# A change to a kernel

A Trainium2 kernel in raw Bass. Each change is traced through the code before it is run; then its result is given, and at the end why.

## The inputs

From the reference program:

~~~python
D_MODEL = 1024
BATCH = 1
SEQ = 1024
DEPTH = 2
DEC_BATCH = 8
DEC_SEQ = 8
PAST_LEN = 1024
PAGE_SIZE = 128
H_A = 4
DH_A = D_MODEL // 8
W_A = H_A * DH_A
CHUNK_A = 64
DH = 64
ROT_DIM = DH // 4
ROPE_THETA = 500000.0
BLK = 128
DIL_WINDOWS = (128, 512, 2048)
DIL_RATES = (1, 4, 16)
N_DIL = 3
H_B = D_MODEL // (2 * DH)
W_B = H_B * DH
H_C = D_MODEL // DH
KV_C = 2
WIN_C = 128
D_FF = 4 * D_MODEL
N_AB = (DEPTH + 1) // 2
N_C = DEPTH // 2
ALPHA = (2.0 * DEPTH) ** 0.25
BETA = (8.0 * DEPTH) ** -0.25
LN_EPS = 1e-5
IN_AB = 4 * W_A + 2 * H_A + 3 * N_DIL * W_B
OUT_AB = W_A + W_B
IN_C = (H_C + 2 * KV_C) * DH
OUT_C = H_C * DH
kernel_name = 'hybrid_mlstm_dilated_swa_decoder_step'
_drawn_inputs = setup_inputs
def setup_inputs(seed: int = 0) -> dict:
    key = jax.random.key(seed)
    ks = jax.random.split(key, 24)
    def nrm(k, shape, scale):
        return jax.random.normal(k, shape, jnp.float32) * scale
    b_gate = jnp.concatenate([nrm(ks[10], (N_AB, H_A), 0.1),
                              jnp.linspace(3.0, 6.0, H_A, dtype=jnp.float32)[None, :] + nrm(ks[11], (N_AB, H_A), 0.1)], axis=-1)
    return {
        'x_prompt': nrm(ks[0], (BATCH, SEQ, D_MODEL), 1.0),
        'x_sample': nrm(ks[1], (DEC_BATCH, DEC_SEQ, D_MODEL), 1.0),
        'state_mlstm_C': nrm(ks[2], (N_AB, DEC_BATCH, H_A, DH_A, DH_A), DH_A ** -0.5),
        'state_mlstm_n': nrm(ks[3], (N_AB, DEC_BATCH, H_A, DH_A), 0.5),
        'state_mlstm_m': nrm(ks[4], (N_AB, DEC_BATCH, H_A), 1.0),
        'cache_dil1_kv': nrm(ks[5], (N_AB, DEC_BATCH, min(DIL_WINDOWS[0], PAST_LEN), 2, H_B, DH), 1.0),
        'cache_dil2_kv': nrm(ks[6], (N_AB, DEC_BATCH, min(DIL_WINDOWS[1], PAST_LEN), 2, H_B, DH), 1.0),
        'cache_dil3_kv': nrm(ks[7], (N_AB, DEC_BATCH, min(DIL_WINDOWS[2], PAST_LEN), 2, H_B, DH), 1.0),
        'cache_swa_kv': nrm(ks[8], (N_C, DEC_BATCH, min(WIN_C, PAST_LEN), 2, KV_C, DH), 1.0),
        'w_in_ab': nrm(ks[9], (N_AB, D_MODEL, IN_AB), D_MODEL ** -0.5),
        'b_gate_ab': b_gate,
        'w_out_ab': nrm(ks[12], (N_AB, OUT_AB, D_MODEL), BETA * OUT_AB ** -0.5),
        'w_in_c': nrm(ks[13], (N_C, D_MODEL, IN_C), D_MODEL ** -0.5),
        'sinks_c': nrm(ks[14], (N_C, H_C), 0.5),
        'w_out_c': nrm(ks[15], (N_C, OUT_C, D_MODEL), BETA * OUT_C ** -0.5),
        'ln1_g': 1.0 + nrm(ks[16], (DEPTH, D_MODEL), 0.05),
        'ln1_b': nrm(ks[17], (DEPTH, D_MODEL), 0.02),
        'ln2_g': 1.0 + nrm(ks[18], (DEPTH, D_MODEL), 0.05),
        'ln2_b': nrm(ks[19], (DEPTH, D_MODEL), 0.02),
        'w_up': nrm(ks[20], (DEPTH, D_MODEL, D_FF), D_MODEL ** -0.5),
        'w_down': nrm(ks[21], (DEPTH, D_FF, D_MODEL), BETA * D_FF ** -0.5),
    }
def setup_inputs(seed=0):
    import zlib
    import numpy as np
    out = dict(_drawn_inputs(seed))
    spreads = {}
    factors = {'sinks_c': 8.0}
    for name, (base, spread) in spreads.items():
        noise = np.random.default_rng([zlib.crc32(name.encode()), seed]).standard_normal(out[name].shape)
        drawn = base * np.exp(spread * noise) if base else spread * noise
        out[name] = __import__('jax').numpy.asarray(drawn.astype(out[name].dtype))
    for name, factor in factors.items():
        out[name] = (out[name] * factor).astype(out[name].dtype)
    return out
~~~

## The kernel

This version passes the check below. Parts that the changes do not touch are left out, as marked.

~~~python
from contextlib import ExitStack
import numpy as np
import concourse.bass as bass
from concourse import mybir
F32 = mybir.dt.float32
F32R = mybir.dt.float32r
ALU = mybir.AluOpType
ACT = mybir.ActivationFunctionType
AX = mybir.AxisListType
P = 128
D = 1024
KT = D // P
SEQ = 1024
NT = SEQ // P
BD, TD = 8, 8
NS = BD * TD
# ... lines 17 to 19 left out
HB, DH = 8, 64
WB = HB * DH
NG = 3
# ... lines 23 to 30 left out
SCALE = DH ** -0.5
NEG = -1e30
# ... lines 33 to 60 left out
    sel = np.zeros((P, HA * P))
# ... lines 62 to 91 left out
    at, cols = {}, 0
# ... lines 93 to 98 left out
class Count:
    def __init__(self, sem, per=1, credit=0, pre=0):
        self.sem, self.per, self.credit, self.pre = sem, per, credit, pre
    def done(self, n, c=0, back=0):
        return n * self.per + (self.credit + self.pre + c + 1 - back)
def hold(eng):
    eng.nop(nofuse=True)
# ... lines 106 to 156 left out
    cst = env["cst"]
    ident = cst("ident")
    with ExitStack() as ctx:
        def sb(nm, shape):
            return ctx.enter_context(nc.sbuf_tensor(f"{name}_{nm}", shape, F32))
        def ps(nm):
            return ctx.enter_context(nc.psum_tensor(f"{name}_{nm}", [P, 512], F32))
        def sem(nm):
            return env["sems"].enter_context(nc.semaphore(f"{name}_{nm}"))
# ... lines 166 to 170 left out
        kT = [sb(f"kT{i}", [P, UT, P]) for i in range(2)]
        VW = ZW - QW - KW
        vb = [sb(f"vb{i}", [P, VW]) for i in range(2)]
        prob = sb("prob", [P, H, NK])
        pT = sb("pT", [P, PAIRS, 4 if prev else 2, P])
        osb = [sb(f"o{i}", [P, H * DH + 2 * H]) for i in range(2)]
        nmx = sb("nmx", [P, H])
# ... lines 178 to 183 left out
            rden = sb("rden", [P, H])
        mask_odd = cst(cfg["mask"])
        ps_z = [ps(f"ps_z{i}") for i in range(2)]
        ps_t = [ps(f"ps_t{i}") for i in range(2)]
        ps_s = [ps(f"ps_s{i}") for i in range(2)]
        ps_o = [ps(f"ps_o{i}") for i in range(H * DH // 512)]
# ... lines 190 to 194 left out
        t_full = Count(sem("t_full"), U, pre=2)
        t_free = Count(sem("t_free"), U, pre=2, credit=2)
        z_full = Count(sem("z_full"), NCH)
        z_free = Count(sem("z_free"), NCH, credit=2)
        s_full = Count(sem("s_full"), PAIRS)
        s_free = Count(sem("s_free"), PAIRS, credit=2)
        max_ready = Count(sem("max_ready"), H // 4)
# ... lines 202 to 206 left out
        o_full = Count(sem("o_full"), 1, credit=1)
        o_free = Count(sem("o_free"), 1, credit=1)
# ... lines 209 to 401 left out
            def link(ins):
                steps[0] += 1
                ins.then_inc(dve_step, 1)
                dve.wait_ge(dve_step, base[0] + steps[0])
# ... lines 406 to 487 left out
def mlstm(nc, env, cfg):
# ... lines 489 to 491 left out
    W, w_sems, cst = cfg["w"], cfg["w_sems"], env["cst"]
    ident, sel, ones = cst("ident"), cst("sel"), cst("ones")
    KSCALE = DA ** -0.5
    with ExitStack() as ctx:
        def sb(nm, shape):
            return ctx.enter_context(nc.sbuf_tensor(f"m_{nm}", shape, F32))
        def sem(nm):
            return env["sems"].enter_context(nc.semaphore(f"m_{nm}"))
# ... lines 500 to 507 left out
        kT = sb("kT", [P, HA, P])
# ... lines 509 to 514 left out
        cols = sb("cols", [P, P])
# ... lines 516 to 529 left out
        t_full, t_free = Count(sem("t_full"), U, pre=2), Count(sem("t_free"), U, pre=2, credit=2)
        z_full, z_free = Count(sem("z_full"), NCH), Count(sem("z_free"), NCH, credit=2)
        abs_ready, log_ready, z_ready = (Count(sem(s)) for s in ("abs_ready", "log_ready", "z_ready"))
        rows_ready, d_full, s_full = (Count(sem(s)) for s in ("rows_ready", "d_full", "s_full"))
# ... lines 534 to 543 left out
        ps_t = [ps(f"ps_t{i}") for i in range(2)]
        ps_s, ps_d, ps_o, ps_m = ps("ps_s"), ps("ps_d"), ps("ps_o"), ps("ps_m")
        def head(t, h, w=P):
            return t[:, h * w:(h + 1) * w]
        def tbank(par, c):
            return ps_t[(par * U + c) % 2] if c >= 0 else ps_t[c % 2]
        with nc.Block() as block:
# ... lines 551 to 583 left out
            def _(pe):
                def x_transposes(n, c, i_next, par):
                    pe.wait_ge(x_loaded[par], 16 * (i_next + 1))
                    for half in range(2):
                        bank = tbank(par ^ 1, c + half) if c >= 0 else ps_t[half]
# ... lines 589 to 647 left out
            def _(act):
# ... lines 649 to 651 left out
                def x_out(n, c, par):
                    for half in range(2):
                        bank = tbank(par ^ 1, c + half) if c >= 0 else ps_t[half]
# ... lines 655 to 706 left out
            def _(dve):
                steps, base = [0], [0]
                def link(ins):
                    steps[0] += 1
                    ins.then_inc(dve_step, 1)
                    dve.wait_ge(dve_step, base[0] + steps[0])
                def z_out(n, par, chunks):
                    for c in chunks:
                        dve.wait_ge(z_full.sem, z_full.done(n, c))
                        src = ps_z[(par * NCH + c) % 2][:, 0:widths[c]]
# ... lines 717 to 737 left out
                per_pair = 2 * 12
# ... lines 739 to 795 left out
        mlstm_sample(nc, env, cfg, dict(z=z[0], logs=logs[0], qT=qT, kT=kT, sb=sb, sem=sem, ctx=ctx))
def mlstm_sample(nc, env, cfg, m):
    z, logs, qT, kT, sb, sem, ctx = (m[k] for k in ("z", "logs", "qT", "kT", "sb", "sem", "ctx"))
    cst = env["cst"]
    ident, sel, ones, blk = cst("ident"), cst("sel"), cst("ones"), cst("blk")
# ... lines 801 to 808 left out
    cols = sb("s_cols", [NS, P])
# ... lines 810 to 820 left out
    loaded, cleared, stored = sem("s_loaded"), sem("s_cleared"), sem("s_stored")
    qk_full, qk_out, rows_out, scanned, d_full = (sem(f"s_{x}") for x in ("qk_full", "qk_out", "rows_out", "scanned", "d_full"))
    cols_out, ecol_out, il_out, masked, w_out, sw_out = (sem(f"s_{x}") for x in ("cols_out", "ecol_out", "il_out", "masked", "w_out", "sw_out"))
    kw_out, vb_out, qn_out, inter_full, inter_out, n_full = (sem(f"s_{x}") for x in ("kw_out", "vb_out", "qn_out", "inter_full", "inter_out", "n_full"))
    num_out, back_full, sig_out, c_full, c_out, ga_out, nn_out, step = (sem(f"s_{x}") for x in ("num_out", "back_full", "sig_out", "c_full", "c_out", "ga_out", "nn_out", "step"))
    A, B, S, Dm, X, Y, N, M = (ctx.enter_context(nc.psum_tensor(f"m_s_ps{i}", [P, 512], F32)) for i in range(8))
    with nc.Block() as block:
# ... lines 828 to 863 left out
        def _(pe):
# ... lines 865 to 895 left out
            last.then_inc(n_full, 1)
# ... lines 897 to 910 left out
        def _(act):
            act.wait_ge(qk_full, 1)
            nc.scalar.copy(lrow[:, :], B[0:HA, 0:NS])
            nc.scalar.copy(frow[:, :], B[32:32 + HA, 0:NS]).then_inc(rows_out, 1)
            nc.scalar.copy(qT[:, :, 0:NS], A[:, 0:HA * NS].rearrange("p (h t) -> p h t", t=NS))
            nc.scalar.copy(kT[:, :, 0:NS], A[:, HA * NS:2 * HA * NS].rearrange("p (h t) -> p h t", t=NS)).then_inc(qk_out, 1)
            nc.scalar.activation(sig[:, :], z[0:NS, 3 * WA:4 * WA], ACT.Exp, scale=-1.0).then_inc(sig_out, 1)
            act.wait_ge(d_full, 1)
            nc.scalar.copy(cols[:, :], X[0:NS, 0:P]).then_inc(cols_out, 1)
            nc.scalar.activation(il[:, :], M[:, 0:HA * BD], ACT.Exp).then_inc(il_out, 1)
# ... lines 921 to 923 left out
            nc.scalar.activation(ecol[:, 2 * HA:3 * HA], cols[:, 96:96 + HA], ACT.Exp).then_inc(ecol_out, 1)
# ... lines 925 to 929 left out
            nc.scalar.copy(inter[:, :, 0:NS], Y[:, 0:HA * NS].rearrange("p (h t) -> p h t", t=NS)).then_inc(inter_out, 1)
            act.wait_ge(n_full, 1)
            nc.scalar.copy(num_in[:, :], N[0:NS, :]).then_inc(num_out, 1)
        @block.vector
        def _(dve):
            count = [0]
            def link(ins):
                count[0] += 1
                ins.then_inc(step, 1)
                dve.wait_ge(step, count[0])
            def by_seq(t):
                return t.rearrange("p (b t) -> p b t", t=TD)
            dve.wait_ge(loaded, 16 * (HA + 5))
# ... lines 943 to 954 left out
            dve.tensor_tensor(by_seq(rows[32:32 + HA, 0:NS]), by_seq(urow[:, :]), end.broadcast_to([HA, BD, TD]), ALU.add)
            dve.tensor_tensor(by_seq(rows[96:96 + HA, 0:NS]), by_seq(rrow[:, :]),
                              m0[:, :].rearrange("h (b o) -> h b o", o=1).broadcast_to([HA, BD, TD]), ALU.add)
            link(dve.tensor_tensor(ial[:, :].rearrange("h (b o) -> h b o", o=1), end, m0[:, :].rearrange("h (b o) -> h b o", o=1), ALU.add))
            dve.tensor_tensor(ild[:, :, :], ident[0:HA, 0:HA].rearrange("h (g o) -> h g o", o=1).broadcast_to([HA, HA, BD]),
                              ial[:, :].rearrange("h (o b) -> h o b", o=1).broadcast_to([HA, HA, BD]), ALU.mult)\
                .then_inc(scanned, 1)
            dve.wait_ge(d_full, 1)
            dve.tensor_tensor(wt[:, :, :], Dm[0:NS, 0:HA * NS].rearrange("p (h t) -> p h t", t=NS),
                              cst("m_sampleT")[0:NS, :].rearrange("p (o t) -> p o t", o=1).broadcast_to([NS, HA, NS]),
# ... lines 965 to 969 left out
            for h in range(HA):
                last = dve.tensor_tensor(by_seq(qn[:, h, :]), by_seq(qT[:, h, 0:NS]),
                                         n0[:, h, :].rearrange("p (b o) -> p b o", o=1).broadcast_to([P, BD, TD]), ALU.mult)
# ... lines 973 to 975 left out
            link(dve.reciprocal(sig[:, :], sig[:, :]))
# ... lines 977 to 985 left out
            dve.reciprocal(nq[:, 2 * HA:3 * HA], nq[:, 0:HA])
            for h in range(HA):
                c = slice(h * P, (h + 1) * P)
                last = dve.scalar_tensor_tensor(out=num[:, c], in0=A[0:NS, c], scalar=ecol[:, 2 * HA + h:2 * HA + h + 1],
                                                in1=num_in[:, c], op0=ALU.mult, op1=ALU.add)
            link(last)
            for h in range(HA):
                c = slice(h * P, (h + 1) * P)
                last = dve.scalar_tensor_tensor(out=ga[:, c], in0=num[:, c], scalar=nq[:, 2 * HA + h:2 * HA + h + 1],
                                                in1=sig[:, c], op0=ALU.mult, op1=ALU.mult)
            last.then_inc(ga_out, 1)
            dve.wait_ge(il_out, 1)
            for u in range(2 * HA):
                h, half = u // 2, u % 2
                dve.wait_ge(c_full, u + 1)
                for q in range(4):
                    b = 4 * half + q
                    last = dve.scalar_tensor_tensor(out=C0[:, b // 2, b % 2, h, :], in0=C0[:, b // 2, b % 2, h, :],
                                                    scalar=il[:, h * BD + b:h * BD + b + 1],
                                                    in1=(B, X)[u % 2][:, q * DA:(q + 1) * DA], op0=ALU.mult, op1=ALU.add)
                last.then_inc(c_out, 1)
            n_all = n0[:, :, :].rearrange("p h b -> p (h b)")
            link(dve.tensor_tensor(n_all, n_all, il[:, :], ALU.mult))
            dve.tensor_tensor(n_all, n_all, M[:, 64:64 + HA * BD], ALU.add).then_inc(nn_out, 1)
@own_semaphores
def sample_attention(nc, env, cfg):
    cst = env["cst"]
    ident = cst("ident")
    NB = 9
    ROWS = HB * TD
    KEYS = NB * P + NG * TD
    with ExitStack() as ctx:
        def sb(nm, shape):
            return ctx.enter_context(nc.sbuf_tensor(f"s_{nm}", shape, F32))
        def ps(nm):
            return ctx.enter_context(nc.psum_tensor(f"s_{nm}", [P, 512], F32))
        def sem(nm):
            return env["sems"].enter_context(nc.semaphore(f"sa_{nm}"))
        kv = [sb(f"kv{i}", [P, NB, 2 * WB]) for i in range(2)]
        new = [sb(f"new{i}", [TD, 3, NG, WB]) for i in range(2)]
        qk_new = sb("qk_new", [P, 2, NG * 4, TD])
        qblk = sb("qblk", [P, NG, 4, ROWS])
        kT = [sb(f"kT{i}", [P, 4, P]) for i in range(2)]
        prob = sb("prob", [ROWS, KEYS])
        mx = sb("mx", [ROWS, 4])
        nmx = sb("nmx", [ROWS, 1])
        den = sb("den", [ROWS, 1])
# ... lines 1033 to 1054 stand in the diff
                def load(i, par):
# ... lines 1056 to 1074 stand in the diff
                with sp.Fori(0, BD // 2 - 1) as i:
                    for par in range(2):
# ... lines 1077 to 1173 stand in the diff
                def link(ins):
# ... lines 1175 to 1212 stand in the diff
    ident = cst("ident")
    KV, G = KVC * DH, HC // KVC
    KEYS = P + TD
    Q, HB4 = BD * P // 512, 512 // P
    with ExitStack() as ctx:
        def sb(nm, shape):
            return ctx.enter_context(nc.sbuf_tensor(f"w_{nm}", shape, F32))
        def ps(nm):
            return ctx.enter_context(nc.psum_tensor(f"w_{nm}", [P, 512], F32))
        def sem(nm):
            return env["sems"].enter_context(nc.semaphore(f"ws_{nm}"))
        kv = sb("kv", [P, BD, 2 * KV])
        new = sb("new", [NS, (HC + 2 * KVC) * DH])
        qT = sb("qT", [P, BD, HC, TD])
        kT = sb("kT", [P, BD, P])
        knT = sb("knT", [P, NS])
        prob = sb("prob", [P, BD, KEYS])
        pn = sb("pn", [P, BD * (NS + TD)])
        mx, nmx, den, sk = (sb(x, [P, BD]) for x in ("mx", "nmx", "den", "sk"))
        sinkc = sb("sinkc", [P, 1])
        pT = sb("pT", [P, BD, P])
        pnT = sb("pnT", [NS, BD, P])
        ob = sb("ob", [P, BD, DH])
        ps_q, ps_n, ps_sn = ps("ps_q"), ps("ps_n"), ps("ps_sn")
        ps_k = [ps(f"ps_k{i}") for i in range(Q)]
        ps_s = [ps(f"ps_s{i}") for i in range(Q)]
        kv_loaded, new_loaded, sink_loaded, cleared, step, stored = (
            sem(x) for x in ("kv_loaded", "new_loaded", "sink_loaded", "cleared", "step", "stored"))
        q_full, q_out, k_full, k_out, s_full, nmx_ready, e_done, pn_ready, pt_full, pt_out, o_full, ob_ready = (
            sem(x) for x in ("q_full", "q_out", "k_full", "k_out", "s_full", "nmx_ready", "e_done", "pn_ready", "pt_full",
                             "pt_out", "o_full", "ob_ready"))
        def blocks(bank, w=P):
            return bank[:, :].rearrange("p (b w) -> p b w", w=w)
        def seqs(i):
            return slice(i * HB4, (i + 1) * HB4)
        with nc.Block() as block:
            @block.sync
            def _(sp):
                sp.dma_start(new[:, :], cfg["zs"]).then_inc(new_loaded, 16)
                sp.dma_start(kv[:, :, :], cfg["cache"].rearrange("b s x h d -> s b (x h d)")).then_inc(kv_loaded, 16)
                for h in range(HC):
                    sp.dma_start(sinkc[h * TD:(h + 1) * TD, :], cfg["sinks"][:, h:h + 1].to_broadcast([TD, 1])).then_inc(sink_loaded, 16)
                sp.wait_ge(ob_ready, 2 * Q)
                out = cfg["out"].rearrange("(b t) (h d) -> h t b d", t=TD, d=DH)
                for h in range(HC):
                    sp.dma_start(out[h], ob[h * TD:(h + 1) * TD, :, :]).then_inc(stored, 16)
                sp.wait_ge(stored, 16 * HC)
# ... lines 1260 to 1264 left out
            def _(pe):
                pe.wait_ge(new_loaded, 16)
                for j in range(HC // 2):
                    last = pe.transpose(ps_q[:, j * NS:(j + 1) * NS], new[:, j * P:(j + 1) * P], ident[0:NS, 0:NS])
                last.then_inc(q_full, 1)
                pe.transpose(ps_n[:, 0:NS], new[:, HC * DH:HC * DH + KV], ident[0:NS, 0:NS]).then_inc(k_full, 1)
                pe.wait_ge(kv_loaded, 16)
                for b in range(BD):
                    last = pe.transpose(blocks(ps_k[b // HB4])[:, b % HB4, :], kv[:, b, 0:KV], ident)
# ... lines 1274 to 1276 left out
                for b in range(BD):
# ... lines 1278 to 1285 left out
                    last = pe.matmul(blocks(ps_s[b // HB4])[:, b % HB4, :], qt, kT[:, b, :], start=True, stop=True)
                    if b % HB4 == HB4 - 1:
                        last.then_inc(s_full, 1)
                for b in range(BD):
                    pe.wait_ge(e_done, b + 1)
# ... lines 1291 to 1294 left out
                for b in range(BD):
                    bank = (ps_q, ps_n)[b // HB4]
# ... lines 1297 to 1300 left out
                for b in range(BD):
# ... lines 1302 to 1304 left out
                    if b % HB4 == HB4 - 1:
                        last.then_inc(o_full, 1)
            @block.scalar
            def _(act):
                act.wait_ge(k_full, 1)
                nc.scalar.copy(knT[:, :], ps_n[:, 0:NS]).then_inc(k_out, 1)
                for i in range(Q):
                    act.wait_ge(k_full, 2 + i)
                    nc.scalar.copy(kT[:, seqs(i), :], blocks(ps_k[i])).then_inc(k_out, 1)
                act.wait_ge(nmx_ready, 1)
                for b in range(BD):
                    nc.scalar.activation(prob[:, b, :], prob[:, b, :], ACT.Exp, bias=nmx[:, b:b + 1], scale=SCALE,
                                         accum_out=den[:, b:b + 1]).then_inc(e_done, 1)
                nc.scalar.activation(sk[:, :], sk[:, :], ACT.Exp).then_inc(e_done, 1)
                for i in range(Q):
                    act.wait_ge(pt_full, i + 1)
                    nc.scalar.copy(pT[:, seqs(i), :], blocks(ps_k[i])).then_inc(pt_out, 1)
                for i, bank in enumerate((ps_q, ps_n)):
                    act.wait_ge(pt_full, Q + i + 1)
                    nc.scalar.copy(pnT[:, seqs(i), :], bank[0:NS, :].rearrange("p (b w) -> p b w", w=P)).then_inc(pt_out, 1)
            @block.vector
            def _(dve):
                steps = [0]
                def link(ins):
                    steps[0] += 1
                    ins.then_inc(step, 1)
                    dve.wait_ge(step, steps[0])
# ... lines 1332 to 1336 left out
                for a in range(KVC):
                    for two in range(2):
                        src = heads[two * DH:(two + 1) * DH, :, a * G // 2:(a + 1) * G // 2, :]
# ... lines 1340 to 1343 left out
                for i in range(Q):
                    dve.wait_ge(s_full, i + 1)
# ... lines 1346 to 1354 left out
                dve.tensor_tensor(sk[:, :], sinkc[:, :].broadcast_to([P, BD]), mx[:, :], ALU.subtract).then_inc(nmx_ready, 1)
                dve.wait_ge(e_done, BD + 1)
                dve.tensor_copy(pn[:, :].rearrange("p (b w) -> p b w", w=NS + TD)[:, :, 0:TD], prob[:, :, P:KEYS]).then_inc(pn_ready, 1)
                link(dve.tensor_tensor(den[:, :], den[:, :], sk[:, :], ALU.add))
                link(dve.reciprocal(den[:, :], den[:, :]))
                for i in range(Q):
                    dve.wait_ge(o_full, i + 1)
                    for a in range(KVC):
                        rows = slice(a * G * TD, (a + 1) * G * TD)
                        dve.tensor_tensor(ob[rows, seqs(i), :], blocks(ps_s[i])[rows, :, a * DH:(a + 1) * DH],
                                          wide(den[rows, seqs(i)], DH), ALU.mult).then_inc(ob_ready, 1)
def layer_norm(nc, dve, link, t, rows, y, ln_ready, rstd_ready, n, normed, normed_sem):
    for half in range(2):
        last = dve.bn_stats(t["stats"][0:rows, half, :], y[:, half * 512:(half + 1) * 512])
# ... lines 1369 to 1379 left out
LN_LINKS = 6
# ... lines 1381 to 1390 left out
def output_projection(nc, env, name, cfg):
    cst, merge, W = env["cst"], cfg["merge"], cfg["w"]
    ident = cst("ident")
    with ExitStack() as ctx:
        def sb(nm, shape, dt=F32):
            return ctx.enter_context(nc.sbuf_tensor(f"{name}_{nm}", shape, dt))
        def ps(nm):
            return ctx.enter_context(nc.psum_tensor(f"{name}_{nm}", [P, 512], F32))
        def sem(nm):
            return env["sems"].enter_context(nc.semaphore(f"{name}_{nm}"))
# ... lines 1401 to 1412 left out
        ps_t = [ps(f"ps_t{i}") for i in range(2)]
# ... lines 1414 to 1416 left out
        stored = [sem(f"stored{i}") for i in range(2)]
# ... lines 1418 to 1421 left out
        t_full, t_free = Count(sem("t_full"), 2), Count(sem("t_free"), 2, credit=2)
# ... lines 1423 to 1425 left out
        with nc.Block() as block:
            @block.sync
            def _(sp):
                def ahead(t, i, par, pairs):
                    return row_tiles(t[2 * P * pairs:SEQ], 1, i, par)[0]
# ... lines 1431 to 1444 left out
                def store(i, par, n):
                    sp.wait_ge(out_ready.sem, out_ready.done(n))
                    hold(sp)
                    sp.dma_start(row_tiles(cfg["out"][0:SEQ, :], 1, i, par)[0], yn[par][:, :]).then_inc(stored[par], 16)
# ... lines 1449 to 1563 left out
            def _(dve):
                MERGE_LINKS = 7 if merge else 0
                steps, base, per_pair = [0], [0], 2 * (MERGE_LINKS + LN_LINKS + 1)
                def link(ins):
                    steps[0] += 1
                    ins.then_inc(step, 1)
                    dve.wait_ge(step, base[0] + steps[0])
                def merge_tile(n, par, i_n):
# ... lines 1572 to 1574 left out
                    mx = og[par][:, :, WB:WB + HB]
# ... lines 1576 to 1619 left out
                per_pair = before + 2 * LN_LINKS
# ... lines 1621 to 1639 left out
def mlp(nc, env, name, cfg):
    cst = env["cst"]
    ident = cst("ident")
# ... lines 1643 to 1646 left out
    with ExitStack() as ctx:
        def sb(nm, shape, dt=F32):
            return ctx.enter_context(nc.sbuf_tensor(f"{name}_{nm}", shape, dt))
        def ps(nm):
            return ctx.enter_context(nc.psum_tensor(f"{name}_{nm}", [P, 512], F32))
        def sem(nm):
            return env["sems"].enter_context(nc.semaphore(f"{name}_{nm}"))
# ... lines 1654 to 1666 left out
        stored = [sem(f"stored{i}") for i in range(2)]
        up_loaded, dn_loaded = sem("up_loaded"), sem("dn_loaded")
        gb_loaded, step, cleared = sem("gb_loaded"), sem("step"), sem("cleared")
        t_full, t_free, x_split, scaled = sem("t_full"), sem("t_free"), sem("x_split"), sem("scaled")
# ... lines 1671 to 1826 left out
                def link(ins):
                    steps[0] += 1
                    ins.then_inc(step, 1)
                    dve.wait_ge(step, steps[0])
# ... lines 1831 to 1889 left out
        def sem(nm):
            return ctx.enter_context(nc.semaphore(nm))
# ... lines 1892 to 1894 left out
        def cst(nm, DRAM=False):
            c0, w = CONST_AT[nm]
            return (a["const"] if DRAM else consts)[:, c0:c0 + w]
        og = [dram(f"og{g}", (SEQ, SROW)) for g in range(NG)]
        zs = dram("zs", (NS, 3 * NG * WB))
# ... lines 1900 to 1905 left out
        env = {"cst": cst, "sems": ctx, "const_loaded": const_loaded}
        w_sems = {}
        def load_columns(eng, slot, name, ranges, src, chunks=None):
# ... lines 1909 to 1964 left out
                kv_tiles=("last", "odd", "all")[g], kv_rows=kv_rows, spread=spread, store_sample=store_sample,
# ... lines 1966 to 2046 left out
~~~

## The check

Each version is built for the chip and then run in the instruction-level simulator with its race detector on. The run must end, and the outputs must be finite and agree with the reference within bounds. A version can fail by a data race, a semaphore race, a deadlock, NaN or inf, wrong values, a read of memory that it has not written, or a refusal by the build. The simulator fills memory that was never written with NaN and refuses most reads of bytes that still belong to an earlier tile. The race detector takes semaphore waits and drains, with what follows from them, as order. Queue order serves between TensorE's matmuls and transposes, except in the row-tile case below; on another engine it does not order a compute instruction's write after an earlier compute instruction's read, whatever the distance. It also counts as data races, when nothing orders them, two engines on one PSUM bank and 32-partition quadrant, reads included; two matmuls from different row tiles of one tiling mode into one bank and quadrant; and two Pool instructions in which different Q7 cores both read or both write the same 16 partitions, the cores being counted from each operand's start partition. A wait on an engine's compute instruction covers its earlier compute instructions. Most reads of SBUF or PSUM bytes last written under another tensor's name are refused, padding included.

## Change 1, to the kernel above

~~~diff
--- before.py
+++ after.py
@@ -1033,22 +1033,27 @@
         rden = sb("rden", [ROWS, 1])
         pT = sb("pT", [P, NB, ROWS])
         pTn = sb("pTn", [TD, NG, ROWS])
-        sel = sb("sel", [ROWS, HB, DH])
-        ob = [sb(f"ob{i}", [ROWS, DH]) for i in range(2)]
-        ob_raw = sb("ob_raw", [ROWS, DH])
+        rdiag = sb("rdiag", [ROWS, ROWS])
+        oT = sb("oT", [P, 4, BD, TD])
+        ob = sb("ob", [NS, 4, P])
         ps_n = ps("ps_n")
         ps_t = [ps("ps_t0"), ps("ps_t1")]
         ps_s = [ps(f"ps_s{i}") for i in range(3)]
         ps_o = ps("ps_o")
-        loaded = [sem(f"loaded{i}") for i in range(2)]
-        stored = [sem(f"stored{i}") for i in range(2)]
+        loaded = [[sem(f"loaded{g}_{i}") for i in range(2)] for g in range(NG)]
+        AMT = (32, 16, 32)
         TU = NB + 4
-        t_full, t_free = Count(sem("t_full"), TU), Count(sem("t_free"), TU, credit=2)
-        n_full, q_ready, s_full, e_done, o_full, o_free, ob_ready, max_ready = (
-            Count(sem(x)) for x in ("n_full", "q_ready", "s_full", "e_done", "o_full", "o_free", "ob_ready", "max_ready"))
+        NEXT = NB - 1
+        t_full, t_free = Count(sem("t_full"), TU, pre=1), Count(sem("t_free"), TU, credit=2, pre=1)
+        n_full, q_ready, s_full, e_done, o_full, r_ready, max_ready = (
+            Count(sem(x)) for x in ("n_full", "q_ready", "s_full", "e_done", "o_full", "r_ready", "max_ready"))
         n_out, step = Count(sem("n_out")), sem("step")
-        o_free = Count(o_free.sem, 1, credit=1)
-        AMT = 16 * 5
+        max_ready, o_free = Count(max_ready.sem, 1, credit=1), Count(sem("o_free"), 1, credit=1)
+        out_full, ob_ready, stored = sem("out_full"), sem("ob_ready"), sem("stored")
+        def tbank(par, c):
+            return ps_t[(par * TU + c + 1) % 2]
+        def kslot(par, c):
+            return kT[(par * TU + c) % 2]
         with nc.Block() as block:
             @block.sync
             def _(sp):
@@ -1056,19 +1061,14 @@
                     def seq(t):
                         return t.rearrange("(b two) s x h d -> two b s (x h d)", two=2)[par, i]
                     c1, c2, c3 = (seq(c) for c in cfg["caches"])
-                    sp.dma_start(kv[par][:, 0, :], c1).then_inc(loaded[par], 16)
-                    sp.dma_start(kv[par][:, 1:5, :], c2.rearrange("(p j) c -> p j c", j=4)).then_inc(loaded[par], 16)
+                    sp.dma_start(new[par][:, :, :, :],
+                                 cfg["zs"].rearrange("(b two t) (j g c) -> two b t j g c", two=2, t=TD, j=3, g=NG)[par, i])\
+                        .then_inc(loaded[0][par], 16)
+                    sp.dma_start(kv[par][:, 0, :], c1).then_inc(loaded[0][par], 16)
+                    sp.dma_start(kv[par][:, 1:5, :], c2.rearrange("(p j) c -> p j c", j=4)).then_inc(loaded[1][par], 16)
                     c3 = c3.rearrange("(p a j) c -> a p j c", a=4, j=4)
                     for a in range(2):
-                        sp.dma_start(kv[par][64 * a:64 * a + 64, 5:9, :], c3[a]).then_inc(loaded[par], 16)
-                    sp.dma_start(new[par][:, :, :, :],
-                                 cfg["zs"].rearrange("(b two t) (j g c) -> two b t j g c", two=2, t=TD, j=3, g=NG)[par, i])\
-                        .then_inc(loaded[par], 16)
-                def store(i, par, n):
-                    sp.wait_ge(ob_ready.sem, ob_ready.done(n))
-                    out = cfg["out"].rearrange("(b two t) (h d) -> two b h t d", two=2, t=TD, d=DH)[par, i]
-                    for h in range(HB):
-                        sp.dma_start(out[h], ob[par][h * TD:(h + 1) * TD, :]).then_inc(stored[par], 16)
+                        sp.dma_start(kv[par][64 * a:64 * a + 64, 5:9, :], c3[a]).then_inc(loaded[2][par], 16)
                 load(0, 0)
                 load(0, 1)
                 cfg["prefetch"](sp)
@@ -1077,97 +1077,131 @@
                         n = 2 * i + par
                         sp.wait_ge(o_full.sem, o_full.done(n))
                         load(i + 1, par)
-                        store(i, par, n)
-                for par in range(2):
-                    store(BD // 2 - 1, par, BD - 2 + par)
-                for par in range(2):
-                    sp.wait_ge(stored[par], 16 * HB * (BD // 2 + 1))
+                sp.wait_ge(ob_ready, 1)
+                sp.dma_start(cfg["out"], ob[:, :, :].rearrange("p u d -> p (u d)")).then_inc(stored, 16)
+                sp.wait_ge(stored, 16)
             @block.tensor
             def _(pe):
-                with pe.Fori(0, BD // 2) as i:
-                    for par in range(2):
-                        n = 2 * i + par
-                        pe.wait_ge(loaded[par], AMT * (i + 1))
-                        pe.wait_ge(o_free.sem, o_free.done(n, back=1))
-                        hold(pe)
-                        for kind in range(2):
-                            for g in range(NG):
-                                for u in range(4):
-                                    c = (kind * NG * 4 + g * 4 + u) * TD
-                                    last = pe.transpose(ps_n[:, c:c + TD], new[par][:, kind, g, u * P:(u + 1) * P], ident[0:TD, 0:TD])
-                        last.then_inc(n_full.sem, 1)
-                        def block_transposes(c):
-                            pe.wait_ge(t_free.sem, t_free.done(n, c, back=2))
-                            for u in range(4):
-                                last = pe.transpose(ps_t[(par * TU + c) % 2][:, u * P:(u + 1) * P],
-                                                    kv[par][:, c, u * P:(u + 1) * P], ident)
-                            last.then_inc(t_full.sem, 1)
-                        def group(c):
-                            return 0 if c == 0 else (1 if c < 5 else 2)
-                        block_transposes(0)
-                        for c in range(NB):
-                            if c + 1 < NB:
-                                block_transposes(c + 1)
-                            if c == 0:
-                                pe.wait_ge(q_ready.sem, q_ready.done(n))
-                            pe.wait_ge(t_free.sem, t_free.done(n, c))
-                            for u in range(4):
-                                pe.matmul(ps_s[c // 4][0:ROWS, (c % 4) * P:(c % 4 + 1) * P], qblk[:, group(c), u, :],
-                                          kT[(par * TU + c) % 2][:, u, :], start=(u == 0), stop=(u == 3))
+                def block_transposes(n, par, i, c, use):
+                    for g, first in enumerate((0, 1, 5)):
+                        if c == first:
+                            pe.wait_ge(loaded[g][par], AMT[g] * (i + 1))
+                    pe.wait_ge(t_free.sem, t_free.done(n, use, back=2))
+                    hold(pe)
+                    for u in range(4):
+                        last = pe.transpose(tbank(par, use)[:, u * P:(u + 1) * P],
+                                            kv[par][:, c, u * P:(u + 1) * P], ident)
+                    last.then_inc(t_full.sem, 1)
+                def ahead(n, par, i, use_par):
+                    pe.wait_ge(loaded[0][par], AMT[0] * (i + 1))
+                    hold(pe)
+                    for kind in range(2):
                         for g in range(NG):
                             for u in range(4):
-                                last = pe.matmul(ps_s[2][0:ROWS, P + g * TD:P + (g + 1) * TD], qblk[:, g, u, :],
-                                                 qk_new[:, 1, g * 4 + u, :], start=(u == 0), stop=(u == 3))
-                        last.then_inc(s_full.sem, 1)
-                        pe.wait_ge(e_done.sem, e_done.done(n))
-                        for t, (a, b) in enumerate(((0, 4), (4, 8), (8, 9))):
-                            pe.wait_ge(t_free.sem, t_free.done(n, NB + t, back=2))
-                            hold(pe)
-                            bank = ps_t[(par * TU + NB + t) % 2]
-                            for c in range(a, b):
-                                last = pe.transpose(bank[:, (c - a) * ROWS:(c - a + 1) * ROWS], prob[:, c * P:(c + 1) * P],
-                                                    ident[0:ROWS, 0:ROWS])
-                            last.then_inc(t_full.sem, 1)
-                        pe.wait_ge(t_free.sem, t_free.done(n, NB + 3, back=2))
+                                c = (kind * NG * 4 + g * 4 + u) * TD
+                                last = pe.transpose(ps_n[:, c:c + TD], new[par][:, kind, g, u * P:(u + 1) * P], ident[0:TD, 0:TD])
+                    last.then_inc(n_full.sem, 1)
+                    pe.wait_ge(t_free.sem, t_free.done(n, NEXT, back=2) if n is not None else 2)
+                    hold(pe)
+                    for u in range(4):
+                        last = pe.transpose(tbank(use_par, NEXT if n is not None else -1)[:, u * P:(u + 1) * P],
+                                            kv[par][:, 0, u * P:(u + 1) * P], ident)
+                    last.then_inc(t_full.sem, 1)
+                def group(c):
+                    return 0 if c == 0 else (1 if c < 5 else 2)
+                def attend(n, par, i, last_one):
+                    pe.wait_ge(q_ready.sem, q_ready.done(n))
+                    pe.wait_ge(max_ready.sem, max_ready.done(n, back=1))
+                    for c in range(NB):
+                        if c + 1 < NB:
+                            block_transposes(n, par, i, c + 1, c)
+                        pe.wait_ge(t_free.sem, t_free.done(n, c - 1))
                         hold(pe)
+                        for u in range(4):
+                            pe.matmul(ps_s[c // 4][0:ROWS, (c % 4) * P:(c % 4 + 1) * P], qblk[:, group(c), u, :],
+                                      kslot(par, c)[:, u, :], start=(u == 0), stop=(u == 3))
+                    for g in range(NG):
+                        for u in range(4):
+                            last = pe.matmul(ps_s[2][0:ROWS, P + g * TD:P + (g + 1) * TD], qblk[:, g, u, :],
+                                             qk_new[:, 1, g * 4 + u, :], start=(u == 0), stop=(u == 3))
+                    last.then_inc(s_full.sem, 1)
+                    if not last_one:
+                        ahead(n, par ^ 1, i + par, par)
+                    pe.wait_ge(r_ready.sem, r_ready.done(n))
+                    for t, (a, b) in enumerate(((0, 4), (4, 8), (8, 9))):
+                        pe.wait_ge(t_free.sem, t_free.done(n, NB + t, back=2))
+                        hold(pe)
+                        bank = tbank(par, NB + t)
+                        for c in range(a, b):
+                            last = pe.matmul(bank[:, (c - a) * ROWS:(c - a + 1) * ROWS], prob[:, c * P:(c + 1) * P],
+                                             rdiag[:, :], start=True, stop=True)
+                        last.then_inc(t_full.sem, 1)
+                    pe.wait_ge(t_free.sem, t_free.done(n, NB + 3, back=2))
+                    hold(pe)
+                    for g in range(NG):
+                        last = pe.matmul(tbank(par, NB + 3)[0:TD, g * ROWS:(g + 1) * ROWS],
+                                         prob[:, NB * P + g * TD:NB * P + (g + 1) * TD], rdiag[:, :], start=True, stop=True)
+                    last.then_inc(t_full.sem, 1)
+                    pe.wait_ge(o_free.sem, o_free.done(n, back=1))
+                    pe.wait_ge(t_free.sem, t_free.done(n, NB + 3))
+                    hold(pe)
+                    for u in range(4):
+                        cols = slice(u * 2 * TD, (u + 1) * 2 * TD)
+                        for c in range(NB):
+                            pe.matmul(ps_o[:, cols], kv[par][:, c, WB + u * P:WB + (u + 1) * P], pT[:, c, cols],
+                                      start=(c == 0), stop=False)
                         for g in range(NG):
-                            last = pe.transpose(ps_t[(par * TU + NB + 3) % 2][0:TD, g * ROWS:(g + 1) * ROWS],
-                                                prob[:, NB * P + g * TD:NB * P + (g + 1) * TD], ident[0:ROWS, 0:ROWS])
-                        last.then_inc(t_full.sem, 1)
-                        pe.wait_ge(t_free.sem, t_free.done(n, NB + 3))
-                        for c in range(NB):
-                            pe.matmul(ps_o[0:ROWS, :], pT[:, c, :], kv[par][:, c, WB:2 * WB], start=(c == 0), stop=False)
-                        for g in range(NG):
-                            last = pe.matmul(ps_o[0:ROWS, :], pTn[:, g, :], new[par][:, 2, g, :], start=False, stop=(g == NG - 1))
-                        last.then_inc(o_full.sem, 1)
+                            last = pe.matmul(ps_o[:, cols], new[par][:, 2, g, u * P:(u + 1) * P], pTn[:, g, cols],
+                                             start=False, stop=(g == NG - 1))
+                    last.then_inc(o_full.sem, 1)
+                ahead(None, 0, 0, 0)
+                with pe.Fori(0, BD // 2 - 1) as i:
+                    for par in range(2):
+                        attend(2 * i + par, par, i, False)
+                for par in range(2):
+                    attend(BD - 2 + par, par, BD // 2 - 1, par == 1)
+                pe.wait_ge(o_free.sem, o_free.done(BD - 1))
+                for u in range(4):
+                    last = pe.transpose(ps_n[0:NS, u * P:(u + 1) * P], oT[:, u, :, :].rearrange("p b t -> p (b t)"), ident)
+                last.then_inc(out_full, 1)
             @block.scalar
             def _(act):
-                with act.Fori(0, BD // 2) as i:
+                def keys_out(n, use, par, slot):
+                    act.wait_ge(t_full.sem, t_full.done(n, use) if n is not None else 1)
+                    nc.scalar.copy(slot[:, :, :].rearrange("p u t -> p (u t)"), tbank(par, use)[:, :]).then_inc(t_free.sem, 1)
+                def new_out(n):
+                    act.wait_ge(n_full.sem, n_full.done(n))
+                    nc.scalar.copy(qk_new[:, :, :, :].rearrange("p a b t -> p (a b t)"), ps_n[:, 0:2 * NG * 4 * TD])\
+                        .then_inc(n_out.sem, 1)
+                def attend(n, par, last_one):
+                    for c in range(1, NB):
+                        keys_out(n, c - 1, par, kslot(par, c))
+                    if not last_one:
+                        new_out(n + 1)
+                        keys_out(n, NEXT, par, kslot(par ^ 1, 0))
+                    act.wait_ge(max_ready.sem, max_ready.done(n))
+                    nc.scalar.activation(prob[:, :], prob[:, :], ACT.Exp, bias=nmx[:, :], scale=SCALE, accum_out=den[:, :])\
+                        .then_inc(e_done.sem, 1)
+                    for t, (a, b) in enumerate(((0, 4), (4, 8), (8, 9))):
+                        act.wait_ge(t_full.sem, t_full.done(n, NB + t))
+                        nc.scalar.copy(pT[:, a:b, :].rearrange("p c r -> p (c r)"), tbank(par, NB + t)[:, 0:(b - a) * ROWS])\
+                            .then_inc(t_free.sem, 1)
+                    act.wait_ge(t_full.sem, t_full.done(n, NB + 3))
+                    nc.scalar.copy(pTn[:, :, :].rearrange("p c r -> p (c r)"), tbank(par, NB + 3)[0:TD, 0:NG * ROWS])\
+                        .then_inc(t_free.sem, 1)
+                new_out(0)
+                keys_out(None, -1, 0, kslot(0, 0))
+                with act.Fori(0, BD // 2 - 1) as i:
                     for par in range(2):
-                        n = 2 * i + par
-                        act.wait_ge(n_full.sem, n_full.done(n))
-                        nc.scalar.copy(qk_new[:, :, :, :].rearrange("p a b t -> p (a b t)"), ps_n[:, 0:2 * NG * 4 * TD])\
-                            .then_inc(n_out.sem, 1)
-                        for c in range(NB):
-                            act.wait_ge(t_full.sem, t_full.done(n, c))
-                            nc.scalar.copy(kT[(par * TU + c) % 2][:, :, :].rearrange("p u t -> p (u t)"), ps_t[(par * TU + c) % 2][:, :])\
-                                .then_inc(t_free.sem, 1)
-                        act.wait_ge(max_ready.sem, max_ready.done(n))
-                        nc.scalar.activation(prob[:, :], prob[:, :], ACT.Exp, bias=nmx[:, :], scale=SCALE, accum_out=den[:, :])\
-                            .then_inc(e_done.sem, 1)
-                        for t, (a, b) in enumerate(((0, 4), (4, 8), (8, 9))):
-                            act.wait_ge(t_full.sem, t_full.done(n, NB + t))
-                            nc.scalar.copy(pT[:, a:b, :].rearrange("p c r -> p (c r)"), ps_t[(par * TU + NB + t) % 2][:, 0:(b - a) * ROWS])\
-                                .then_inc(t_free.sem, 1)
-                        act.wait_ge(t_full.sem, t_full.done(n, NB + 3))
-                        nc.scalar.copy(pTn[:, :, :].rearrange("p c r -> p (c r)"), ps_t[(par * TU + NB + 3) % 2][0:TD, 0:NG * ROWS])\
-                            .then_inc(t_free.sem, 1)
+                        attend(2 * i + par, par, False)
+                for par in range(2):
+                    attend(BD - 2 + par, par, par == 1)
+                act.wait_ge(out_full, 1)
+                nc.scalar.copy(ob[:, :, :].rearrange("p u d -> p (u d)"), ps_n[0:NS, :]).then_inc(ob_ready, 1)
             @block.gpsimd
             def _(pool):
-                for c, k in ((t_free, 2), (o_free, 1)):
+                for c, k in ((t_free, 2), (o_free, 1), (max_ready, 1)):
                     pool.sem_inc(c.sem, k)
-                for par in range(2):
-                    pool.sem_inc(stored[par], 16 * HB)
             @block.vector
             def _(dve):
                 steps, base, per_pair = [0], [0], 2 * 3
@@ -1175,38 +1209,49 @@
                     steps[0] += 1
                     ins.then_inc(step, 1)
                     dve.wait_ge(step, base[0] + steps[0])
-                with dve.Fori(0, BD // 2) as i:
+                def spread_q(n):
+                    dve.wait_ge(n_out.sem, n_out.done(n))
+                    for g in range(NG):
+                        for u in range(4):
+                            last = dve.tensor_tensor(
+                                qblk[:, g, u, :].rearrange("p (h t) -> p h t", t=TD),
+                                qk_new[:, 0, g * 4 + u, :].rearrange("p (o t) -> p o t", o=1).broadcast_to([P, HB, TD]),
+                                cst("headsel").rearrange("p (u h t) -> p u h t", u=4, h=HB)[:, u, :, :], ALU.mult)
+                    last.then_inc(q_ready.sem, 1)
+                def attend(n, i, par, last_one):
+                    dve.wait_ge(s_full.sem, s_full.done(n))
+                    hold(dve)
+                    for t, (a, w) in enumerate(((0, 512), (512, 512), (1024, KEYS - 1024))):
+                        last = dve.tensor_tensor_reduce(out=prob[:, a:a + w], in0=ps_s[t][0:ROWS, 0:w],
+                                                        in1=cst("m_samp")[0:ROWS, a:a + w], scale=1.0, scalar=NEG,
+                                                        op0=ALU.add, op1=ALU.max, accum_out=mx[:, t:t + 1])
+                    link(last)
+                    link(dve.tensor_reduce(mx[:, 3:4], mx[:, 0:3], AX.X, ALU.max))
+                    dve.tensor_scalar(nmx[:, :], mx[:, 3:4], -SCALE, None, ALU.mult).then_inc(max_ready.sem, 1)
+                    if not last_one:
+                        spread_q(n + 1)
+                    dve.wait_ge(e_done.sem, e_done.done(n))
+                    link(dve.reciprocal(rden[:, :], den[:, :]))
+                    dve.tensor_scalar(rdiag[:, :], ident[0:ROWS, 0:ROWS], rden[:, :], None, ALU.mult).then_inc(r_ready.sem, 1)
+                    dve.wait_ge(o_full.sem, o_full.done(n))
+                    src = ps_o[:, 0:ROWS].rearrange("p (u two t) -> p u two t", two=2, t=TD)
+                    for two in range(2):
+                        half = slice(two * DH, (two + 1) * DH)
+                        last = dve.tensor_copy(out_slot(i, par)[half], src[half, :, two, :])
+                    last.then_inc(o_free.sem, 1)
+                def out_slot(i, par):
+                    if isinstance(i, int):
+                        return oT[:, :, 2 * i + par, :]
+                    return oT[:, :, bass.ds(2 * i + par, 1), :].rearrange("p u o t -> p (u o) t")
+                spread_q(0)
+                with dve.Fori(0, BD // 2 - 1) as i:
+                    base[0], steps[0] = i * per_pair, 0
                     for par in range(2):
-                        n = 2 * i + par
-                        if par == 0:
-                            base[0], steps[0] = i * per_pair, 0
-                        dve.wait_ge(n_out.sem, n_out.done(n))
-                        for g in range(NG):
-                            for u in range(4):
-                                last = dve.tensor_tensor(
-                                    qblk[:, g, u, :].rearrange("p (h t) -> p h t", t=TD),
-                                    qk_new[:, 0, g * 4 + u, :].rearrange("p (o t) -> p o t", o=1).broadcast_to([P, HB, TD]),
-                                    cst("headsel").rearrange("p (u h t) -> p u h t", u=4, h=HB)[:, u, :, :], ALU.mult)
-                        last.then_inc(q_ready.sem, 1)
-                        dve.wait_ge(s_full.sem, s_full.done(n))
-                        hold(dve)
-                        for t, (a, w) in enumerate(((0, 512), (512, 512), (1024, KEYS - 1024))):
-                            last = dve.tensor_tensor_reduce(out=prob[:, a:a + w], in0=ps_s[t][0:ROWS, 0:w],
-                                                            in1=cst("m_samp")[0:ROWS, a:a + w], scale=1.0, scalar=NEG,
-                                                            op0=ALU.add, op1=ALU.max, accum_out=mx[:, t:t + 1])
-                        link(last)
-                        link(dve.tensor_reduce(mx[:, 3:4], mx[:, 0:3], AX.X, ALU.max))
-                        dve.tensor_scalar(nmx[:, :], mx[:, 3:4], -SCALE, None, ALU.mult).then_inc(max_ready.sem, 1)
-                        dve.wait_ge(o_full.sem, o_full.done(n))
-                        dve.wait_ge(stored[par], 16 * HB * (i + 1))
-                        dve.reciprocal(rden[:, :], den[:, :])
-                        dve.tensor_tensor(sel[:, :, :], ps_o[0:ROWS, :].rearrange("p (h d) -> p h d", d=DH),
-                                               cst("diag")[0:ROWS, :].rearrange("p (h o) -> p h o", o=1).broadcast_to([ROWS, HB, DH]),
-                                               ALU.mult).then_inc(o_free.sem, 1)
-                        dve.wait_ge(o_free.sem, o_free.done(n))
-                        link(dve.tensor_reduce(ob_raw[:, :], sel[:, :, :].rearrange("p h d -> p d h"), AX.X, ALU.add))
-                        dve.tensor_scalar(ob[par][:, :], ob_raw[:, :], rden[:, :], None, ALU.mult).then_inc(ob_ready.sem, 1)
-                assert steps[0] == per_pair
+                        attend(2 * i + par, i, par, False)
+                    assert steps[0] == per_pair
+                base[0], steps[0] = (BD // 2 - 1) * per_pair, 0
+                for par in range(2):
+                    attend(BD - 2 + par, BD // 2 - 1, par, par == 1)
 @own_semaphores
 def swa_sample(nc, env, cfg):
     cst = env["cst"]
~~~

### Trace

1. Hunks in order.
   - Buffers: `sel` and the two `ob` and `ob_raw` tiles go; `rdiag` [64,64], `oT` [128,4,8,8] and `ob` [64,4,128] come. `loaded` becomes three groups times two parities, with AMT (32,16,32). `t_full` and `t_free` gain `pre=1`. `NEXT = 8`, `tbank` and `kslot` are new; `max_ready` gains a credit.
   - SP: DMAs are regrouped; per-sequence stores become one final store.
   - PE: prelude `ahead(None,...)`, loop of 3 pairs, then two unrolled calls. Softmax scaling moves into `rdiag` matmuls; the output is transposed into `ps_o`.
   - ACT: the matching `keys_out`, `new_out`, `attend`, plus the final copy to `ob`.
   - Pool: credits `t_free` 2, `o_free` 1, `max_ready` 1.
   - DVE: `spread_q`, `rdiag`, `out_slot` copies into `oT`.

2. Loads. Group 0 gets two DMAs (`new`, cache 1), 32 per trip; group 1 one, 16; group 2 two, 32. PE waits `AMT[g] * (i + 1)`: group 0 in `ahead`, group 1 at c=1, group 2 at c=5. Can a later trip's increments fill an earlier wait? `load(i + 1, par)` follows `o_full.done(n)`, which PE raises after all those waits. Closed, and the same wait orders the overwrite of `kv[par]` and `new[par]` after PE's reads.

3. Look-ahead load index. `ahead(n, par ^ 1, i + par, par)`: n=0 asks for (par 1, i 0), n=1 for (0, 1), n=5 for (0, 3), n=6 for (1, 3). SP issues load(3,1) after o_full(5), so n=6 can be served. No cycle there.

4. Bank numbering at the start. `done` is n*13 + credit + pre + c + 1 - back. The prelude uses `tbank(0,-1)` = ps_t[0] and makes t_full 1; ACT's copy makes t_free 3. Number every use globally: prelude 0, use k of sequence n is 13n+k+1. Block c of n goes out as use c-1, so uses 0 to 7 serve blocks 1 to 8, use 8 is the next sequence's block 0, and uses 9 to 12 are the four probability batches. `tbank` gives bank (13n+k+1)%2, alternating.
   Bank reuse at n=0, use k: the wait is 3+k+1-2 = k+2, meaning k evacuations, up to global k-1. That is exactly the previous user of the bank. The matmul of block c waits `done(n, c - 1)` = c+3, meaning c+1 copies, which includes global c. Both are right.

5. `kT` reuse: ACT writes `kslot(par, c)` after t_full of use c-1. PE issues that transpose after the matmuls of block c-2, and a wait on an engine's compute instruction covers its earlier compute instructions. For `kslot(par ^ 1, 0)`, t_full of use 8 follows all of n's score matmuls. Ordered.

6. `qk_new`, `qblk`, `ps_n`. Does ACT's `new_out(n+1)` overwrite `qk_new` under a reader? It waits for n_full, which PE raises after the score matmuls and after `q_ready(n)`, hence after DVE's reads. `spread_q(n+1)` follows `s_full(n)`, so PE has finished with `qblk`. PE's rewrite of `ps_n` follows `q_ready(n)`, which follows n_out(n). All three hold.

7. Softmax buffers. PE's rewrite of `ps_s` waits `max_ready.done(n, back=1)` = n+1, the credit plus n maxima; ACT waits n+2. Both suit the added credit. DVE rewrites `prob`, `rdiag`, `rden` only after `o_full(n)`, which closes PE's reads. PE's `r_ready` wait carries e_done through DVE, so the exponentials are ordered before the `rdiag` matmuls. Links per `attend`: max, reduce, reciprocal, 3, so the pair total is 6 as `per_pair` says; the tail's base 18 fits.

8. Values. out = prob^T times diag(1/den), with K=64 and M=128, gives normalized transposed probabilities. `ps_o[:, cols]` takes v chunk u against columns for heads 2u and 2u+1. Each u group ends before the next `start`, which clears bits and not data, as the Trainium skill's PSUM page states, so finished columns survive. DVE copies rows `half` from head parity `two`. The `(b t)` order in `oT` is sequence 2i+par, agreeing with the load's `(b two)`. `out_slot` with a loop variable groups a size-one dimension with u; whether the builder takes that is not shown.

9. Middle trip, n=3: full uses before it are 1+39 = 40. Uses 0 to 7 bring t_full to 48, `ahead` to 49, the batch t=0 to 50. ACT waits `done(3,9)` = 39+1+9+1 = 50. It agrees.

10. Last sequence. `attend(BD - 2 + par, par, BD // 2 - 1, par == 1)` makes n=7 with `last_one` True. `if not last_one: ahead(...)` skips use 8 on PE, and ACT skips `keys_out(n, NEXT, ...)`. The later batches are still numbered NB+t = 9 to 12. Does anything make up the missing count?
    - t_full before n=7: 1 + 7*13 = 92. Uses 0 to 7: 100.
    - t_free after those copies: 2 + 100 = 102.
    - PE, t=0: waits `t_free.done(7, 9, back=2)` = 91+3+9+1-2 = 102, met; the batch brings t_full to 101.
    - ACT, t=0: waits `t_full.done(7, 9)` = 91+1+9+1 = 102, but t_full is 101.
    - PE, t=1: waits `t_free.done(7, 10, back=2)` = 103, but t_free is 102 and only ACT's blocked copy would raise it.
    Pool increments `t_free` only by the opening credit and `t_full` never. PE and ACT wait on each other.

11. What else hangs with it: DVE waits for `o_full(7)`, and SP for `ob_ready`, which needs ACT's last copy. None of them touches `t_full` or `t_free`, so none releases the pair. n=6 still calls `ahead` and counts a full 13, so the shortage first appears at n=7.

12. Weighing. Order on the shared buffers holds in every place traced, and values are right up to n=6. The builder's view of the `out_slot` rearrange is a lesser, unshown risk. The skipped use 8 leaves t_full at 101 against 102 on every schedule. The forecast is a deadlock in the last decode sequence between PE and ACT.

Verdict before the run: it deadlocks (chance of passing: 3 in 100).

### Result

The version deadlocked.

~~~text
DeadlockException: Deadlock detected!
simulate(): machine quiescent with 12 timeline(s) still parked — deadlock:
  Core 0: PE waits for ACT, ACT waits for PE.
  The program has branches, so an instruction said to be still to come may never run.
  Core 0: PE is stuck at I-4939 (EventSemaphore, just before kernel.py:1136): sa_t_free (Sem253) is 102 and must be >= 103. ACT I-5194 (TensorCopy, kernel.py:1187) would add 1, but ACT is stuck at it; 3 more instructions would add to it.
  Core 0: ACT is stuck at I-5194 (TensorCopy, kernel.py:1187): sa_t_full (Sem252) is 101 and must be >= 102. PE I-4943 (Matmult, kernel.py:1136) would add 1, but comes 4 instructions after I-4939, where PE is stuck; 2 more instructions would add to it.
  Core 0: DVE is stuck at I-5377 (TensorCopy, kernel.py:1240): sa_o_full (Sem164) is 7 a
~~~

## Trying a fix

Step 10 found it: PE stands at t_free 102, needing 103, and ACT at t_full 101, needing 102. With use 8 skipped at n=7, the four probability batches must be numbered 8 to 11 on both engines, in counts and banks alike.

~~~diff
--- before.py
+++ after.py
@@ -1128,21 +1128,22 @@
                     if not last_one:
                         ahead(n, par ^ 1, i + par, par)
+                    late = NEXT if last_one else NB
                     pe.wait_ge(r_ready.sem, r_ready.done(n))
                     for t, (a, b) in enumerate(((0, 4), (4, 8), (8, 9))):
-                        pe.wait_ge(t_free.sem, t_free.done(n, NB + t, back=2))
+                        pe.wait_ge(t_free.sem, t_free.done(n, late + t, back=2))
                         hold(pe)
-                        bank = tbank(par, NB + t)
+                        bank = tbank(par, late + t)
                         for c in range(a, b):
                             last = pe.matmul(bank[:, (c - a) * ROWS:(c - a + 1) * ROWS], prob[:, c * P:(c + 1) * P],
                                              rdiag[:, :], start=True, stop=True)
                         last.then_inc(t_full.sem, 1)
-                    pe.wait_ge(t_free.sem, t_free.done(n, NB + 3, back=2))
+                    pe.wait_ge(t_free.sem, t_free.done(n, late + 3, back=2))
                     hold(pe)
                     for g in range(NG):
-                        last = pe.matmul(tbank(par, NB + 3)[0:TD, g * ROWS:(g + 1) * ROWS],
+                        last = pe.matmul(tbank(par, late + 3)[0:TD, g * ROWS:(g + 1) * ROWS],
                                          prob[:, NB * P + g * TD:NB * P + (g + 1) * TD], rdiag[:, :], start=True, stop=True)
                     last.then_inc(t_full.sem, 1)
                     pe.wait_ge(o_free.sem, o_free.done(n, back=1))
-                    pe.wait_ge(t_free.sem, t_free.done(n, NB + 3))
+                    pe.wait_ge(t_free.sem, t_free.done(n, late + 3))
                     hold(pe)
                     for u in range(4):
@@ -1180,13 +1181,14 @@
                         new_out(n + 1)
                         keys_out(n, NEXT, par, kslot(par ^ 1, 0))
+                    late = NEXT if last_one else NB
                     act.wait_ge(max_ready.sem, max_ready.done(n))
                     nc.scalar.activation(prob[:, :], prob[:, :], ACT.Exp, bias=nmx[:, :], scale=SCALE, accum_out=den[:, :])\
                         .then_inc(e_done.sem, 1)
                     for t, (a, b) in enumerate(((0, 4), (4, 8), (8, 9))):
-                        act.wait_ge(t_full.sem, t_full.done(n, NB + t))
-                        nc.scalar.copy(pT[:, a:b, :].rearrange("p c r -> p (c r)"), tbank(par, NB + t)[:, 0:(b - a) * ROWS])\
+                        act.wait_ge(t_full.sem, t_full.done(n, late + t))
+                        nc.scalar.copy(pT[:, a:b, :].rearrange("p c r -> p (c r)"), tbank(par, late + t)[:, 0:(b - a) * ROWS])\
                             .then_inc(t_free.sem, 1)
-                    act.wait_ge(t_full.sem, t_full.done(n, NB + 3))
-                    nc.scalar.copy(pTn[:, :, :].rearrange("p c r -> p (c r)"), tbank(par, NB + 3)[0:TD, 0:NG * ROWS])\
+                    act.wait_ge(t_full.sem, t_full.done(n, late + 3))
+                    nc.scalar.copy(pTn[:, :, :].rearrange("p c r -> p (c r)"), tbank(par, late + 3)[0:TD, 0:NG * ROWS])\
                         .then_inc(t_free.sem, 1)
                 new_out(0)
~~~

At n=7 the first batch waits for t_free 101 and raises t_full to 101, which ACT now awaits. The last copy brings t_free to 106, as PE's final wait asks. Banks still alternate, and nothing later uses these counts. Earlier sequences keep their numbers. What remains is code that the deadlock hid: the output transpose into ps_n, ob, and the single store. Their waits trace through, so a pass is likely. Chance of passing: 85 in 100.

The patched version passed the check.

The run confirms that numbering the last sequence's batches 8 to 11 on PE and ACT lets it finish; it also covers the output transpose, `ob` and the single store, which the deadlock hid. The patched version was not run on a chip. The patch cures the fault: waits and `tbank` now follow the uses issued. It adds no wait and gives up no part of the change. The try's "must" is too strict for the banks. PE waits for `t_free` 102, the copy of use 7, before the score matmuls of block 8. With the counts mended, the old bank numbers would therefore also have been safe, as both engines use the same ones.

## Why change 1 failed

The deciding rule is from the code: the increments actually issued must reach each `done` value, and PE and ACT must name the same bank for a use, after PE has awaited the copy of that bank's earlier contents. `Count.done` charges `TU` uses for each earlier sequence and `c + 1` uses within the current one, so an omitted use leaves every later target one too high. Before the change every sequence, the last included, issued all 13 uses in one loop. The waits and increments are in the program itself, so a chip would hang too; not run there.

The trace in hindsight. Step 10 decided it: use 8 is skipped on both engines while the later numbers stay put, and its figures recount correctly. Step 11's DVE wait on `o_full` also matches, since the message shows 7 there.

The count for n=3 in step 9 holds (50 on both sides), and so does the n=6 remark in step 11. Step 8 left open whether the builder takes the `out_slot` rearrange; the failing version reached simulation, so it does. The orderings closed in steps 5 to 7 are consistent with the patched version passing, which leaves those buffers' protection as it was.

To carry over. When a trip omits a use of a resource counted by a fixed number of uses per trip, recount every later semaphore target and check every later bank index, in that trip and in any after it, on every engine that counts the resource.
